# A change to a kernel

A Trainium2 kernel in raw Bass. Each change is traced through the code before it is run; then its result is given, and at the end why.

## The inputs

From the reference program:

~~~python
D_MODEL = 1024
BATCH = 1
SEQ = 1024
DEPTH = 1
D_CONV = D_MODEL
CONV_A_WIDTH = 31
D_RNN = 1536
N_RNN_HEADS = 16
RNN_HEAD_DIM = D_RNN // N_RNN_HEADS
CONV_B_WIDTH = 4
LRU_C = 8.0
D_FF = 4 * D_MODEL
EPS = 1e-6
SPLITS = (D_CONV, D_CONV, D_RNN, D_RNN, D_MODEL, D_MODEL)
D_IN = sum(SPLITS)
CHUNK = 64
GROUP_W = 512
N_GROUPS = 3
D_MIX = N_GROUPS * GROUP_W
H_A = 4
DH_A = GROUP_W // H_A
CONV_K = 4
POOL_WINDOWS = (2, 4, 8, 16)
N_POOL = len(POOL_WINDOWS)
DC_B = GROUP_W // N_POOL
H_C = 4
DH_C = GROUP_W // H_C
N_MEM = 256
_SIZES = (2 * GROUP_W, GROUP_W, GROUP_W, GROUP_W, 2 * H_A, GROUP_W, GROUP_W, GROUP_W, GROUP_W)
N_IN = sum(_SIZES)
_OFFS = tuple(int(v) for v in np.cumsum(_SIZES)[:-1])
_drawn_inputs = setup_inputs
def setup_inputs(seed=0):
    out = dict(first_inputs(seed))
    for name, value in second_inputs(seed + 1).items():
        if name != "x":
            out[name + "_2"] = value
    return out
def setup_inputs(seed=0):
    import zlib
    import numpy as np
    out = dict(_drawn_inputs(seed))
    spreads = {}
    factors = {'g_mix': 4.681,
     'conv_a_b': 3.622,
     'ln_g': 16.255,
     'ln_b': 26.858,
     'b_rg_a': 8.0,
     'b_rg_x': 8.0,
     'g_mlp': 3.041,
     'conv_b_2': 40.015,
     'mem_norm_g_2': 8.0,
     'mlstm_norm_g_2': 4.378,
     'pool_scale_2': 4.824}
    for name, (base, spread) in spreads.items():
        noise = np.random.default_rng([zlib.crc32(name.encode()), seed]).standard_normal(out[name].shape)
        drawn = base * np.exp(spread * noise) if base else spread * noise
        out[name] = __import__('jax').numpy.asarray(drawn.astype(out[name].dtype))
    for name, factor in factors.items():
        out[name] = (out[name] * factor).astype(out[name].dtype)
    return out
~~~

## The kernel

This version passes the check below. Parts that the changes do not touch are left out, as marked.

~~~python
import concourse.bass as bass
from concourse import mybir
from contextlib import ExitStack
F32 = mybir.dt.float32
F32R = mybir.dt.float32r
ALU = mybir.AluOpType
ACT = mybir.ActivationFunctionType
P = 128
HALF = 512
KB = 1024
SEQ = 1024
D = 1024
# ... lines 13 to 20 left out
NH = GROUP // HD
# ... lines 22 to 24 left out
NT = SEQ // P
DT = D // P
# ... lines 27 to 36 left out
ROWS = sum(n for _, n in PARAMS)
# ... lines 38 to 43 left out
NP, PAIR = NT // 2, 2 * P
PAD_A, PAD_B, PAD_C, PAD_U = TAPS_A - 1, TAPS_B - 1, TAPS_C - 1, 16
SCALE = float(HD) ** -0.5
class Points:
# ... lines 48 to 54 left out
    def up(self, sem, *points, by=1):
        self.count[sem] += by
        for point in points:
            assert not self.rehearsing or point not in self.known, point
            self.known[point] = (sem, self.count[sem])
        return self.sems[sem], by
    def at(self, *point):
        if self.rehearsing and point not in self.known:
            return next(iter(self.sems.values())), 0
        sem, value = self.known[point]
        return self.sems[sem], value
# ... lines 66 to 70 left out
    def wait_ge(self, sem, value):
        if self.past.get(id(sem), 0) < value:
            self.engine.wait_ge(sem, value)
            self.past[id(sem)] = value
# ... lines 75 to 83 left out
        before, self.names[i] = self.names[i], name
        return i, before
def build_program(nc, A, out):
    ctx = ExitStack()
    with ctx:
# ... lines 89 to 105 left out
        cut = lambda half: slice(half * HALF, (half + 1) * HALF)
        par = sb("par", "const", 0, [P, ROWS])
        parh = sb("parh", "const", 2048, [P, ROWS])
        ident = sb("ident", "const", 4096, [P, P])
        ones = sb("ones", "const", 4608, [P, 8])
# ... lines 111 to 121 left out
        ones_sq = sb("ones_sq", "const", 7040, [P, P])
# ... lines 123 to 128 left out
        banks = [ctx.enter_context(nc.psum_tensor(f"bank{i}", [P, HALF], F32)) for i in range(8)]
        mean_banks, sum_banks, stat_bank = banks[4:6], banks[6:8], banks[7]
        raw = [sb(f"raw{i}", "raw", 4096 * i, [P, 1024]) for i in range(2)]
        whi = [sb(f"whi{i}", "split", 8192 * i, [P, 1024], F32R) for i in range(3)]
        wlo = [sb(f"wlo{i}", "split", 8192 * i + 4096, [P, 1024], F32R) for i in range(3)]
# ... lines 134 to 136 left out
        blocks, number = [], {}
# ... lines 138 to 148 left out
        FIRST = [("xb", 0, 0), ("gb", 0, 0), ("gb", 0, 1)]
# ... lines 150 to 221 left out
        def weight_tiles(k):
            _, kt, cols = blocks[k]
            n = kt * cols
            return (raw[k % 2][:, 0:n], whi[k % 3][:, 0:n], wlo[k % 3][:, 0:n])
        def weight_views(k):
            _, kt, cols = blocks[k]
# ... lines 228 to 230 left out
        x_t = A["x_t"].rearrange("(j p) t -> p j t", p=P)
        x_in = sb("x_in", "y", 0, [P, DT, SEQ])
# ... lines 233 to 306 left out
        zc = sb("zc", "g", 12 * KB, [P, SEQ])
# ... lines 308 to 315 left out
        both = lambda p: slice(p * PAIR, (p + 1) * PAIR)
# ... lines 317 to 328 left out
        last_raw = sb("last_raw", "h", 48 * KB, [P, NH, PAIR])
        last_hi, last_lo = (sb(f"last_{n}", "h", 52 * KB + 4096 * m, [P, NH, PAIR], F32R) for m, n in enumerate(("hi", "lo")))
# ... lines 331 to 334 left out
        part = small[:, 120:120 + 2 * NT].rearrange("p (t c) -> p t c", c=2)
        flat2 = lambda t: t[:].rearrange("p h t -> p (h t)")
        out_rows = out.rearrange("b (t p) d -> p (b t) d", p=P)
# ... lines 338 to 344 stand in the diff
                    + [f"uc{j}" for j in range(KEPT)])
        signals = ["pe_done", "act_done", "dve_done", "pool_done", "w_hi_done", "w_lo_done"]
        points = Points({n: ctx.enter_context(nc.semaphore(n)) for n in signals}
                        | {f"{n}_landed": ctx.enter_context(nc.semaphore(f"{n}_landed")) for n in landings})
        up, at, now = points.up, points.at, points.now
        place = {}
        def sync(sp):
            w = Once(sp)
            loaded = [0]
            def landed(name, *point):
                return up(f"{name}_landed", *point, by=16)
            def ahead(k):
                while loaded[0] <= min(k + 1, last_block):
                    i = loaded[0]
                    loaded[0] += 1
                    pieces, kt, cols = blocks[i]
                    view = raw[i % 2][:, 0:kt * cols].rearrange("p (k c) -> p k c", k=kt)
                    if i >= 2:
                        w.wait_ge(*at("w", i - 2))
# ... lines 364 to 371 stand in the diff
                    if g:
                        w.wait_ge(*at("gate", g - 1, 2, n, 1))
                    pieces = list(gate_pieces(g, n))
                    for m, (dst, src) in enumerate(pieces):
# ... lines 376 to 384 stand in the diff
            ahead(1)
            for j in range(2, DT, 2):
                load_x(1, j)
            sp.dma_start(mask[:], A["mask"]).then_inc(*landed("mask", ("mask",)))
            ahead(number["xb", 0, 2] + 3)
            def spill(j):
                ahead(number["va", j + 2] + 1)
                w.wait_ge(*at("uc", j))
                sp.dma_start(uc_dram[j], u_in[j % 2][:, 0:SEQ]).then_inc(*landed(f"spill{j % 2}", ("spilled", j)))
# ... lines 394 to 401 left out
            for j in range(KEPT):
                w.wait_ge(*at("spilled", j))
                sp.dma_start(uc[j][:], uc_dram[j]).then_inc(*landed(f"uc{j}", ("reloaded", j)))
            ahead(number["ya", DT - 1] + 3)
            for j in range(DT):
                ahead(number["wo", j] + 2)
                for half in range(2):
# ... lines 409 to 413 left out
                    sp.dma_start(xcols[half][:], x_t[:, j, cut(half)]).then_inc(
                        *landed(f"xc{half}", ("xcols", j, half)))
            ahead(number["w1", FC - 1, DT - 1] + 2)
            w.wait_ge(*at("w1", FC - 1, DT - 1, 1))
            sp.dma_start(mem_in[:], A["mem_2"][0].rearrange("(t p) d -> p t d", p=P)).then_inc(*landed("mem", ("mem_in",)))
            w.wait_ge(*at("cleared"))
            for c0, col in ((0, Y_G), (32, Y_G + NH), (64, Y_G), (96, Y_G + NH)):
                sp.dma_start(gates_raw[:, :, c0:c0 + NH], gate_cols(col)).then_inc(
                    *landed("gates", *([("gates_in",)] if c0 == 96 else [])))
            sp.dma_start(rcnt[:], A["rcnt"]).then_inc(*landed("rcnt", ("rcnt",)))
            ahead(number["w2", FC - 1, DT - 1] + 2)
# ... lines 425 to 431 stand in the diff
            sp.dma_start(rows_dram[1], R(4)).then_inc(*landed("row_out"))
            sp.dma_start(mp_dram, mp4).then_inc(*landed("row_out", ("rows_out",)))
            w.wait_ge(*at("rows_out"))
            sp.dma_start(mprev[:].rearrange("p (h c) -> p h c", h=NH), mp_dram.partition_broadcast(P)).then_inc(
                *landed("mp", ("mprev",)))
            def load_maxima(c):
                tok = slice(c * P, (c + 1) * P)
                if c >= 2:
                    w.wait_ge(*at("den", c - 2))
                sp.dma_start(M_[c % 2][:], rows_dram[0, :, tok].partition_broadcast(P)).then_inc(*landed(f"mb{c % 2}", ("mb", c)))
            def load_floors(c):
                tok = slice(c * P, (c + 1) * P)
                if c >= 2:
                    w.wait_ge(*at("v2", c - 2))
                sp.dma_start(N_[c % 2][:], rows_dram[1, :, tok].partition_broadcast(P)).then_inc(*landed(f"nb{c % 2}", ("nb", c)))
            def store_gate(g):
                for half in range(2):
                    w.wait_ge(*at("za_gate", g, half))
                    sp.dma_start(sz_dram[g, :, cut(half)], work[0][:, cut(half)]).then_inc(*landed(f"sz_out{half}", ("sz_out", g, half)))
            def load_gate(p):
# ... lines 452 to 455 left out
                sp.dma_start(sz[:, 0:NH - 1, both(p)], sz_dram[0:NH - 1, :, both(p)].rearrange("h p t -> p h t")).then_inc(
                    *landed(f"sz_in{p}", ("sz", p)))
            def store(t):
                w.wait_ge(*at("x3", t))
                sp.dma_start(out_rows[:, t, :], x3[t % 4][:]).then_inc(*landed(f"out{t % 4}", ("stored", t)))
# ... lines 461 to 468 left out
            for c in range(NT):
# ... lines 470 to 474 left out
                if c == NH - 1:
                    w.wait_ge(*at("za", NH - 1, 1))
                    sp.dma_start(last_raw[:], w_out2[0:GROUP, 3 * PAIR:4 * PAIR].rearrange("(k p) c -> p k c", p=P)).then_inc(
                        *landed("last", ("last_raw",)))
                    sp.dma_start(grow[:], A["final_norm_g_2"].partition_broadcast(P)).then_inc(*landed("gain", ("gain",)))
# ... lines 480 to 490 left out
        def tensor(pe):
# ... lines 492 to 499 left out
            def three_products(target, left, right, start, point=None, stop=True):
# ... lines 501 to 504 left out
                if point:
                    last.then_inc(*up("pe_done", *point))
            def block_product(k, name, right, right_name, half, c=0, kt=DT, k0=0, stop=True, used=True):
                hi, lo = weight_views(k)
                b = bank(*name)
                w.wait_ge(*at("w", k))
                cs = slice(c * P, (c + 1) * P)
                for n in range(kt):
                    w.wait_ge(*at(f"{right_name}_lo", k0 + n, half))
                    point = [name] + ([("used", k)] if used else []) if n == kt - 1 else None
                    three_products(b[:], (hi[:, n, cs], lo[:, n, cs]),
# ... lines 516 to 524 left out
            def spread(column, half, name, b=None):
# ... lines 526 to 530 left out
                last.then_inc(*up("pe_done", (name, half)))
            def x_sums(half):
                b = bank("x_sums", half)
                w.wait_ge(*at("x_total", DT - 1, half))
                for q in range(4):
                    last = pe.matmul(b[:, q:q + 1], x_total[half][:, q * P:(q + 1) * P], ones[:, 0:1], start=True, stop=True)
                last.then_inc(*up("pe_done", ("x_sum", half)))
            def x_spread(half):
                w.wait_ge(*at("ident"))
                w.wait_ge(*at(f"x{half}"))
                spread(0, half, "x_scale")
# ... lines 542 to 554 stand in the diff
                rows_ = [a for a, cc in PAIRS if cc == c]
                for n in range(2):
                    w.wait_ge(*at("gate_w", g, n))
                    for half in range(2):
# ... lines 559 to 561 left out
                            last = pe.matmul(b[:], gate_w[n][:, PAIRS.index((a, c)), :], v[a][:, cut(half)], start=m == 0,
                                             stop=m == len(rows_) - 1)
                        last.then_inc(*up("pe_done", ("gate", g, c, n, half)))
# ... lines 565 to 576 stand in the diff
            for g in range(NG):
                for t in range(1 if g else 2, GT):
                    block(("gb", g, t), h, "h")
# ... lines 580 to 601 left out
            def mean_sum(half):
                w.wait_ge(*at("uc_total", DT - 1, half))
                w.wait_ge(*at("free", *sum_users[half]))
                pe.matmul(mean_banks[half][:], ones_sq[:], uc_total[:, cut(half)], start=True, stop=True).then_inc(
                    *up("pe_done", ("mean_sum", half)))
            def var_sum(half):
                w.wait_ge(*at("sq_total", DT - 1, half))
                w.wait_ge(*at("free", *sum_users[2 + half]))
                pe.matmul(sum_banks[half][:], ones_sq[:], sq_total[:, cut(half)], start=True, stop=True).then_inc(
                    *up("pe_done", ("var_sum", half)))
# ... lines 612 to 630 left out
            def x1_sum(half):
                w.wait_ge(*at("square_total", DT - 1, half))
                pe.matmul(sum_banks[half][:], ones_sq[:], squares[half][:], start=True, stop=True, skip_group_check=True).then_inc(
# ... lines 634 to 637 left out
            def stat_sums(half):
# ... lines 639 to 643 left out
                last.then_inc(*up("pe_done", ("stat", half)))
            def turn_memory(j):
# ... lines 646 to 650 left out
                turned.then_inc(*up("pe_done", ("mem_turned", j)))
            def key_block(c):
                k, b = number["kv", c], bank("kv", c)
                hi, lo = weight_views(k)
# ... lines 655 to 659 left out
            def value_block(c, value_banks):
                k = number["kv", c]
                hi, lo = weight_views(k)
# ... lines 663 to 690 left out
            def tiles_together(keys, half, right, right_name, middle=None):
                together = [bank(*key, half) for key in keys]
                for n in range(DT):
# ... lines 694 to 696 left out
                    for key, b in zip(keys, together):
                        if key == ("gates",):
# ... lines 699 to 702 left out
                            if n == DT - 1:
                                last.then_inc(*up("pe_done", (*key, half)))
                            continue
                        hi, lo = weight_views(number[key])
# ... lines 707 to 724 left out
            def pool_product(g):
                k = number["pw", g]
                hi, lo = weight_views(k)
# ... lines 728 to 742 left out
            last.then_inc(*up("pe_done", ("x_turned",)))
# ... lines 744 to 749 left out
            for g in range(NH):
                for tp in range(NT // 2):
# ... lines 752 to 757 left out
                    last.then_inc(*up("pe_done", ("scores", g, tp)))
                block(("zc", g), h3, "h3")
                for tp in range(NT // 2):
# ... lines 761 to 765 left out
                    last.then_inc(*up("pe_done", ("pt_turned", g, tp)))
                if g + 1 < NH:
                    block(("qc", g + 1), h3, "h3")
                for half in range(2):
# ... lines 770 to 774 left out
                    last.then_inc(*up("pe_done", ("read_out", g, half)))
# ... lines 776 to 779 left out
            def turn_values(g):
                w.wait_ge(*at("v_copy", g, 1))
                for half in range(2):
# ... lines 783 to 785 left out
                    last.then_inc(*up("pe_done", ("v_turned", g, half)))
# ... lines 787 to 793 left out
            def front(c):
# ... lines 795 to 799 left out
                last.then_inc(*up("pe_done", ("qk_scores", c)))
                if c < NT - 1:
# ... lines 802 to 804 left out
                    last.then_inc(*up("pe_done", ("k_turned", c)))
            def back(c):
# ... lines 807 to 818 left out
                last.then_inc(*up("pe_done", ("num", c)))
# ... lines 820 to 825 left out
                last.then_inc(*up("pe_done", ("den", c)))
# ... lines 827 to 836 left out
                last.then_inc(*up("pe_done", ("kv_chunk", c)))
            def head_var(c):
# ... lines 839 to 841 left out
                pe.matmul(b[:], mean_sq[:], flat2(D_[c % 2]), start=True, stop=True).then_inc(*up("pe_done", ("head_var", c)))
            def multiply_out(t):
                half, tok, own = t // 4, slice(t * P, (t + 1) * P), slice((t % 2) * P, (t % 2 + 1) * P)
                for m in range(2):
                    b = bank("oa", t, m)
                    w.wait_ge(*at("ya_lo", t))
                    for c in (2 * m, 2 * m + 1):
                        if c < 3:
                            k = number["oa", c]
                            w.wait_ge(*at("w", k))
                            hi, lo = weight_views(k)
                        else:
                            w.wait_ge(*at("last_lo"))
                            hi, lo = last_hi, last_lo
                        for g in range(NH):
                            three_products(b[:, (c % 2) * PAIR:(c % 2 + 1) * PAIR],
                                           (ya_hi[:, t // 2, g, own], ya_lo[:, g, tok]), (hi[:, g, :], lo[:, g, :]),
# ... lines 859 to 863 left out
                    last.then_inc(*up("pe_done", ("oa", t, m)))
# ... lines 865 to 883 left out
        def scalar(act):
            w = Once(act)
            split = [0]
            def ahead(k):
                while split[0] <= min(k, last_block):
                    i = split[0]
                    split[0] += 1
                    raw_, hi, _ = weight_tiles(i)
                    w.wait_ge(*at("raw", i))
# ... lines 893 to 898 stand in the diff
                return banks[place[name]]
            def split_hi(name, hi, source, scale=1.0):
                act.activation(hi, source, ACT.Copy, scale=scale).then_inc(*did(name))
            def root(columns, name):
# ... lines 903 to 915 stand in the diff
                for j in tiles:
                    w.wait_ge(*at("x_z", j, half))
                    w.wait_ge(*at(*FIRST[2], half))
# ... lines 919 to 934 stand in the diff
            for j in range(DT):
                x_square(j, 1)
            def xb_tile(g, t, halves=(0, 1)):
                j = g * GT + t
                for half in halves:
                    w.wait_ge(*(at("scaled", "xb", g, t, half) if ("xb", g, t) in FIRST else at("xb", g, t, half)))
# ... lines 941 to 945 left out
            def gb_tile(g, t, halves=(0, 1)):
                j = g * GT + t
                for half in halves:
                    w.wait_ge(*(at("scaled", "gb", g, t, half) if ("gb", g, t) in FIRST else at("gb", g, t, half)))
# ... lines 950 to 959 left out
                elif g:
# ... lines 961 to 1025 left out
            w.wait_ge(*at("par"))
# ... lines 1027 to 1219 left out
            def gate_rows(half):
# ... lines 1221 to 1226 left out
                for r0 in (0, 32):
                    act.activation(row[4][r0:r0 + NH, cut(half)], b[64 + r0:64 + r0 + NH, :], ACT.Copy).then_inc(
                        *did(*([("low_gates", half), ("free", "gates", half)] if r0 else [])))
            def u_tile(g, half):
                w.wait_ge(*at("u", g, half))
                w.wait_ge(*(at("pooled_lo", g - 1) if g else at("u_clear")))
                act.activation(uw[0][:, PAD_U + half * HALF:PAD_U + (half + 1) * HALF], bank("u", g, half)[:], ACT.Copy).then_inc(
# ... lines 1234 to 1261 left out
            for g in range(NH):
# ... lines 1263 to 1271 left out
                if g == 0:
                    w.wait_ge(*at("gates_sum", 1))
                    act.activation(R(2), row[1][32:32 + NH, :], ACT.Copy).then_inc(*did(("f_row",)))
# ... lines 1275 to 1282 left out
            def qc_tile(g):
                ahead(number["qc", g] + 2)
                for half in range(2):
                    w.wait_ge(*at("qc", g, half))
                    w.wait_ge(*(at("scores", g - 1, NT // 2 - 1) if g else at("yp_product", NH - 1, 1)))
                    act.activation(qc[:, cut(half)], bank("qc", g, half)[:], ACT.Copy).then_inc(
                        *did(("qc_copy", g, half), ("free", "qc", g, half)))
            qc_tile(0)
            for g in range(NH):
# ... lines 1292 to 1302 left out
                for half in range(2):
                    w.wait_ge(*at("zc", g, half))
                    w.wait_ge(*(at("zc_gate", g - 1, half) if g else at("yp_product", NH - 1, 1)))
                    act.activation(tmp2[half][:], bank("zc", g, half)[:], ACT.Tanh, scale=0.5).then_inc(*did(("zc_tanh", g, half)))
                for tp in range(NT // 2):
# ... lines 1308 to 1310 left out
                    act.activation(pt[:, :, tp * 2 * P:(tp + 1) * 2 * P], bank("pt", g, tp)[:].rearrange("p (m t) -> p m t", m=NM),
                                   ACT.Copy).then_inc(*did(("pt", g, tp), ("free", "pt", g, tp)))
# ... lines 1313 to 1323 left out
            for j in range(2 * NH):
                to = (q_all if j < NH else k_all)[:, j % NH, :]
                ahead(number["qk", j] + 2)
                for half in range(2):
                    w.wait_ge(*at("qk", j, half))
                    w.wait_ge(*(at("qk_conv", j - 1) if j else at("qk_pad")))
                    act.activation(work[0][:, PAD_C + half * HALF:PAD_C + (half + 1) * HALF], bank("qk", j, half)[:], ACT.Copy).then_inc(
# ... lines 1331 to 1334 left out
            for g in range(NH):
                ahead(number["v", g] + 2)
                for half in range(2):
# ... lines 1338 to 1342 left out
                    act.activation(work[g % 2][:, cut(half)], bank("v", g, half)[:], ACT.Copy).then_inc(
# ... lines 1344 to 1402 left out
            def split_heads(tiles):
                tok, p = slice(tiles[0] * P, (tiles[-1] + 1) * P), tiles[0] // 2
                own = slice(tiles[0] % 2 * P, (tiles[-1] % 2 + 1) * P)
                w.wait_ge(*at("heads", tiles[-1]))
                w.wait_ge(*at("za", NH - 1, 1))
                split_hi(("ya_hi", tiles[-1]), ya_hi[:, p, :, own], o_all[:, :, tok])
            def multiply_out(t):
                for m in range(2):
# ... lines 1411 to 1414 left out
                    act.activation(x3[t % 4][:, m * HALF:(m + 1) * HALF], b[:], ACT.Copy).then_inc(*did(("x3_copy", t, m)))
                    w.wait_ge(*now("act_done"))
                    act.activation(b[:], b[:], ACT.Square, accum_out=part[:, t, m:m + 1]).then_inc(
# ... lines 1418 to 1423 left out
            for c in range(NT):
# ... lines 1425 to 1427 left out
                    floors(NT - 1)
                back(c)
# ... lines 1430 to 1438 stand in the diff
                if c == 3:
                    ahead(last_block)
                if c in (6, 7):
# ... lines 1442 to 1447 stand in the diff
                    heads_root([c])
            split_heads([6])
            root(slice(0, 2), "out0")
            multiply_out(4)
            split_heads([7])
            root(slice(2, 4), "out2")
            multiply_out(5)
            root(slice(4, 6), "out4")
            multiply_out(6)
            root(slice(6, 7), "out6")
            multiply_out(7)
            root(slice(7, 8), "out7")
        def vector(dve):
            w = Once(dve)
            split = [0]
            def ahead(k):
                while split[0] <= min(k, last_block):
                    i = split[0]
                    split[0] += 1
                    raw_, hi, lo = weight_tiles(i)
                    w.wait_ge(*at("w_hi", i))
# ... lines 1469 to 1474 stand in the diff
                w.wait_ge(*now("dve_done"))
            def bank(*name):
                return banks[place[name]]
            def split_lo(name, lo, value, hi, *more):
                dve.tensor_tensor(lo, value, hi.bitcast(F32), ALU.subtract).then_inc(*did(name, *more))
            def scaled_lo(name, lo, value, scale, hi, *more):
                dve.scalar_tensor_tensor(lo, value, scale, hi.bitcast(F32), ALU.mult, ALU.subtract).then_inc(*did(name, *more))
# ... lines 1482 to 1487 left out
            dve.memset(ones[:], 1.0).then_inc(*did())
            dve.memset(ones_sq[:], 1.0).then_inc(*did(("ones",)))
# ... lines 1490 to 1493 left out
            def x_tiles(half, *tiles):
                for j in tiles:
                    w.wait_ge(*at("xg_hi", j, half))
                    scaled_lo(("xg_lo", j, half), h[1][j][:, cut(half)], x_in[:, j, cut(half)], C("g_mix", j), h[0][j][:, cut(half)])
            def x_totals(half, *tiles):
                total = x_total[half]
                for j in tiles:
                    w.wait_ge(*at("x_square", j, half))
                    own()
                    dve.tensor_tensor(total[:], x_sq[0][:] if j == 1 else total[:], x_sq[j][:], ALU.add).then_inc(
                        *did(("x_total", j, half)))
            def x_factors(half):
                columns = slice(half * 4, half * 4 + 4)
                w.wait_ge(*at("x_sum", half))
                dve.tensor_scalar(stat[:, columns], bank("x_sums", half)[:, 0:4], 1.0 / D, EPS, ALU.mult, ALU.add).then_inc(
                    *did((f"x{half}_mean",), ("free", "x_sums", half)))
# ... lines 1510 to 1518 left out
            def h_low(j, half):
                w.wait_ge(*at("h_hi", j, half))
                split_lo(("h_lo", j, half), h[1][j][:, cut(half)], x_z[j % 4][:], h[0][j][:, cut(half)])
            def h_tiles(half, *tiles):
                for j in tiles:
                    if half or j >= 4:
                        w.wait_ge(*(at("h_lo", j - 4, half) if j >= 4 else at("h_lo", j + 4, 0)))
                    dve.scalar_tensor_tensor(x_z[j % 4][:], x_in[:, j, cut(half)], C("g_mix", j), x_total[half][:], ALU.mult,
                                             ALU.mult).then_inc(*did(("x_z", j, half)))
                    if j:
# ... lines 1529 to 1546 stand in the diff
            for key in FIRST:
                scaled(key, 0)
            h_tiles(0, 0, 1)
# ... lines 1550 to 1556 left out
            for key in FIRST:
# ... lines 1558 to 1608 left out
            def taps(n):
                n *= 1.75
                while n > 0 and tap[0] < started[0]:
# ... lines 1612 to 1618 left out
                    elif s > LAST:
# ... lines 1620 to 1622 left out
                        elif s == LAST + 2:
                            dve.tensor_tensor(both_[:], both_[:], evens[:, 1:HALF + 1], ALU.subtract).then_inc(*did())
                        else:
                            dve.tensor_tensor(out_[:, 1::2], both_[:], odds[:], ALU.subtract).then_inc(*did(("uc", j)))
# ... lines 1627 to 1647 left out
            def yb_blocks(g):
                for c4 in range(4):
                    for c in range(2):
                        for half in range(2):
# ... lines 1652 to 1654 left out
                            points_ = [("yb_sum", g, j, half), ("free", "yb", g, c4, c, half)]
                            if g == 0:
                                dve.tensor_copy(to, b[:]).then_inc(*did(*points_))
                            else:
                                w.wait_ge(*at("yb_sum", g - 1, j, half))
                                dve.tensor_tensor(to, to, b[:], ALU.add).then_inc(*did(*points_))
# ... lines 1661 to 2006 left out
            def gate_sums():
# ... lines 2008 to 2010 left out
                dve.scalar_tensor_tensor(R(2), R(2), 0.0, R(3), ALU.min, ALU.subtract).then_inc(*did())
# ... lines 2012 to 2017 left out
                dve.tensor_tensor(R(0), R(0), R(3), ALU.subtract).then_inc(*did(("x_row",)))
            def gate_maxima():
                dve.memset(R(4), BIG).then_inc(*did())
                own()
                dve.memset(chunks(4)[:, :, 0:1], -BIG).then_inc(*did())
                own()
                dve.tensor_tensor_scan(R(2), R(4), R(0), -BIG, ALU.min, ALU.max).then_inc(*did())
                own()
                dve.tensor_tensor_scan(mm4, chunks(2)[:, :, P - 1], chunks(3)[:, :, P - 1], 0.0, ALU.max, ALU.add).then_inc(*did())
                dve.memset(mp4, 0.0).then_inc(*did())
                own()
                dve.tensor_copy(mp4[:, 1:NT], mm4[:, 0:NT - 1]).then_inc(*did())
                own()
                dve.tensor_tensor(chunks(1), chunks(2), mp4.unsqueeze(2).broadcast_to([NH, NT, P]), ALU.max).then_inc(*did(("m_row",)))
                own()
                dve.scalar_tensor_tensor(R(4), R(3), -1.0, R(1), ALU.mult, ALU.subtract).then_inc(*did(("nb_row",)))
            def silu2(to, scratch, b, points_):
                dve.scalar_tensor_tensor(to, scratch, 1.0, b, ALU.add, ALU.mult).then_inc(*did(*points_))
# ... lines 2036 to 2045 left out
            def pooled(g):
                window = WINDOWS[g]
                src, step, first = 0, 1, 1
                w.wait_ge(*at("u_copy", g, 1))
                own()
                while step < window:
# ... lines 2052 to 2055 left out
                    src, step = dst, step * 2
# ... lines 2057 to 2061 left out
                dve.scalar_tensor_tensor(uw[src][:, PAD_U:], uw[src][:, PAD_U:], 1.0 / window, uw[0][:, PAD_U:], ALU.mult,
                                         ALU.subtract).then_inc(*did(("pooled", g)))
# ... lines 2064 to 2071 left out
            def yp_tile(g):
                for half in range(2):
# ... lines 2074 to 2081 left out
                    split_lo(("yp_lo", g, half), yp[1][g][:, cut(half)], t[:], yp[0][g][:, cut(half)])
# ... lines 2083 to 2106 left out
            for half in range(2):
                b = bank("y1_scale", half)
                w.wait_ge(*at("y1_scale", half))
                for j in range(DT):
# ... lines 2111 to 2117 stand in the diff
                    scores = bank("scores", g, tp)[:].rearrange("p (q m) -> p q m", q=2)
                    top, total = small[:, 100 + 4 * tp:102 + 4 * tp], small[:, 102 + 4 * tp:104 + 4 * tp]
                    w.wait_ge(*at("scores", g, tp))
# ... lines 2121 to 2126 left out
                    dve.reciprocal(total, total).then_inc(*did())
                    own()
                    for q in range(2):
# ... lines 2130 to 2135 stand in the diff
                        w.wait_ge(*at("yc_product", g - 1, 1))
                    silu2(zc[:, cut(half)], tmp2[half][:], bank("zc", g, half)[:], [("zc_gate", g, half), ("free", "zc", g, half)])
                for half in range(2):
# ... lines 2139 to 2142 left out
                    dve.scalar_tensor_tensor(t[:], b[:], 0.5, zc[:, cut(half)], ALU.mult, ALU.mult).then_inc(
                        *did(("yc_product", g, half), ("free", "read_out", g, half)))
                    w.wait_ge(*at("yc_hi", g, half))
                    split_lo(("yc_lo", g, half), yc[1][g][:, cut(half)], t[:], yc[0][g][:, cut(half)])
# ... lines 2147 to 2174 left out
            def arguments(c):
# ... lines 2176 to 2178 left out
                if c < NT - 1:
                    dve.tensor_tensor(w_view[:, :, c], xc_view[:, :, c], ends_, ALU.subtract).then_inc(*did(("w_arg", c)))
                if 0 < c < NT - 1:
                    w.wait_ge(*at("mprev"))
                    dve.tensor_tensor(a_view[:, :, c], mp_view[:, :, c], ends_, ALU.subtract).then_inc(*did(("a_arg", c)))
# ... lines 2184 to 2186 left out
                dve.tensor_tensor(D_[n][:], mask[:].unsqueeze(1).broadcast_to([P, NH, P]), M_[n][:], ALU.subtract).then_inc(
# ... lines 2188 to 2238 left out
            def norm_rows(tiles):
                columns = slice(tiles[0], tiles[-1] + 1)
                w.wait_ge(*at("x3_square", tiles[-1], 1))
                dve.tensor_tensor(stat[:, columns], part[:, columns, 0], part[:, columns, 1], ALU.add).then_inc(*did())
# ... lines 2243 to 2258 left out
            def scale_heads(tiles):
                tok, p = slice(tiles[0] * P, (tiles[-1] + 1) * P), tiles[0] // 2
# ... lines 2261 to 2268 left out
            def last_head(tiles):
                tok = slice(tiles[0] * P, (tiles[-1] + 1) * P)
                view = o_all[:, NH - 1, tok]
                w.wait_ge(*at("za_gate", NH - 1, 1))
                own()
                dve.tensor_tensor(view, view, work[0][:, tok], ALU.mult).then_inc(*did(("heads", tiles[-1])))
            def low_heads(tiles):
                tok, p = slice(tiles[0] * P, (tiles[-1] + 1) * P), tiles[0] // 2
                own_ = slice(tiles[0] % 2 * P, (tiles[-1] % 2 + 1) * P)
                ov = o_all[:, :, tok]
                w.wait_ge(*at("ya_hi", tiles[-1]))
                split_lo(("ya_lo", tiles[0]), ya_lo[:, :, tok], ov, ya_hi[:, p, :, own_], *([("ya_lo", tiles[1])] if tiles[1:] else []))
# ... lines 2281 to 2287 left out
            for c in range(NT):
                back(c)
                if c == 3:
                    heads_inverse(1, 1)
# ... lines 2292 to 2300 stand in the diff
                    heads_inverse(3, 3)
                    gate_heads([2, 3])
                if c == 7:
# ... lines 2304 to 2312 left out
                    heads_inverse(c - 2, c - 1)
                if c == 6:
                    heads_inverse(4, 5)
# ... lines 2316 to 2321 stand in the diff
            heads_inverse(7, 7)
            gate_heads([7])
# ... lines 2324 to 2327 left out
        def gpsimd(pool):
            w = Once(pool)
            for n in range(2):
                pool.memset(gate_w[n][:], 0.0).then_inc(*up("pool_done", ("gate_w_clear", n)))
            w.wait_ge(*at("w1", FC - 1, DT - 1, 1))
            pool.memset(gates_raw[:], 0.0).then_inc(*up("pool_done", ("cleared",)))
# ... lines 2334 to 2342 left out
def kernel(**inputs):
# ... lines 2344 to 2349 left out
    rcnt = np.ones((P, 16 * NH), np.float32)
# ... lines 2351 to 2359 left out
    for name, a in [*inputs.items(), *constants.items()]:
        a = np.ascontiguousarray(a)
        arrays[f"in_{name}"] = a
        A[name] = nc.dram_tensor(f"in_{name}", a.shape, mybir.dt.from_np(a.dtype), kind="ExternalInput").ap()
# ... lines 2364 to 2367 left out
~~~

## The check

Each version is built for the chip and then run in the instruction-level simulator with its race detector on. The run must end, and the outputs must be finite and agree with the reference within bounds. A version can fail by a data race, a semaphore race, a deadlock, NaN or inf, wrong values, a read of memory that it has not written, or a refusal by the build. The simulator fills memory that was never written with NaN and refuses most reads of bytes that still belong to an earlier tile.

## Change 1, to the kernel above

~~~diff
--- before.py
+++ after.py
@@ -338,7 +338,7 @@
         SA_AT_SILU = [(0, 2), (0, 6), (1, 1)]
         by_half = [(j, half) for half in range(2) for j in range(DT)]
         add_keys = {"yb": GT, "ob": NH, "oc": NH}
-        landings = (["par", "gain_in"] + [f"x{half}_{j}" for half in range(2) for j in range(0, DT, 2)] + ["raw0", "raw1"]
+        landings = (["par", "gain_in"] + [f"x{half}_{j}" for half in range(2) for j in range(DT)] + ["raw0", "raw1"]
                     + ["ident", "mask", "gate0", "gate1", "xc0", "xc1", "mem", "gates", "bias", "rcnt", "row_out", "mp", "last", "gain"]
                     + [f"{n}{i}" for n in ("mb", "nb") for i in range(2)] + [f"sz_in{p}" for p in range(NP)]
                     + ["sz_out0", "sz_out1"] + [f"out{n}" for n in range(4)] + [ "spill0", "spill1"]
@@ -364,8 +364,14 @@
                     for n, ((c0, c1), src) in enumerate(pieces):
                         point = [("raw", i)] if n == len(pieces) - 1 else []
                         sp.dma_start(view[:, :, c0:c1], src).then_inc(*landed(f"raw{i % 2}", *point))
-            def load_x(half, j):
-                sp.dma_start(x_in[:, j:j + 2, cut(half)], x_t[:, j:j + 2, cut(half)]).then_inc(*landed(f"x{half}_{j}", ("x_in", j, half)))
+            def load_x(half, j, n=2):
+                points_ = [("x_in", j + m, half) for m in range(n)]
+                sp.dma_start(x_in[:, j:j + n, cut(half)], x_t[:, j:j + n, cut(half)]).then_inc(*landed(f"x{half}_{j}", *points_))
+            def load_part(i, part):
+                loaded[0] = 2
+                ks, ((_, src),) = slice(part * DT // 2, (part + 1) * DT // 2), blocks[i][0]
+                view = raw[i][:].rearrange("p (k c) -> p k c", k=DT)
+                sp.dma_start(view[:, ks, :], src[:, ks, :]).then_inc(*landed(f"raw{i}", ("raw", i) if part else ("raw", i, 0)))
             def load_gates(g):
                 for n in range(2):
                     w.wait_ge(*at("gate_w_clear", n))
@@ -376,9 +382,11 @@
                         point = [("gate_w", g, n)] if m == len(pieces) - 1 else []
                         sp.dma_start(dst, src).then_inc(*landed(f"gate{n}", *point))
             sp.dma_start(par[:, 0:DT], A["par"][:, 0:DT]).then_inc(*landed("gain_in", ("g_mix",)))
-            for j in range(0, DT, 2):
+            for j in range(4):
+                load_x(0, j, 1)
+                load_part(j % 2, j // 2)
+            for j in range(4, DT, 2):
                 load_x(0, j)
-                ahead(0)
             sp.dma_start(ident[:], A["ident"]).then_inc(*landed("ident", ("ident",)))
             sp.dma_start(par[:, DT:], A["par"][:, DT:]).then_inc(*landed("par", ("par_in",)))
             load_x(1, 0)
@@ -425,7 +433,7 @@
             sp.dma_start(bias[0:NH, 0:1], A["b_gates_2"][:, 0:NH].rearrange("l n -> n l")).then_inc(*landed("bias"))
             sp.dma_start(bias[32:32 + NH, 0:1], A["b_gates_2"][:, NH:2 * NH].rearrange("l n -> n l")).then_inc(
                 *landed("bias", ("bias",)))
-            ahead(number["zc", 0])
+            ahead(number["zc", 0] + 2)
             w.wait_ge(*at("m_row"))
             sp.dma_start(rows_dram[0], R(1)).then_inc(*landed("row_out"))
             w.wait_ge(*at("nb_row"))
@@ -542,13 +550,13 @@
             def x_blocks(keys, half, between=None, right_name="xg"):
                 together = [bank(*key, half) for key in keys]
                 for n in range(DT):
-                    if n == 2 and between:
+                    if n == 5 and between:
                         between(half)
                     w.wait_ge(*at(f"{right_name}_lo", n, half))
                     for key, b in zip(keys, together):
                         k = number[key]
                         hi, lo = weight_views(k)
-                        w.wait_ge(*at("w", k))
+                        w.wait_ge(*(at("w", k, 0) if k < 2 and n < DT // 2 else at("w", k)))
                         point = [(*key, half)] + ([("used", k)] if half else []) if n == DT - 1 else None
                         three_products(b[:], (hi[:, n, :], lo[:, n, :]), (h[0][n][:, cut(half)], h[1][n][:, cut(half)]), n == 0, point)
             def gate_tile(g, c):
@@ -565,12 +573,15 @@
             def conv_blocks(j):
                 block(("va", j), h, "h")
                 block(("ga", j), h, "h")
+            w.wait_ge(*at("ones"))
+            for _ in range(16):
+                pe.matmul(banks[7][:, 0:P], ones_sq[:], ones_sq[:], start=True, stop=True)
             x_blocks(FIRST[:2], 0)
             x_blocks(FIRST[2:], 0, x_sums)
+            x_blocks(FIRST[:1], 1)
             x_spread(0)
-            x_blocks(FIRST[:1], 1)
-            x_blocks(FIRST[1:2], 1, x_sums)
-            x_blocks(FIRST[2:], 1)
+            x_blocks(FIRST[1:2], 1)
+            x_blocks(FIRST[2:], 1, x_sums)
             x_spread(1)
             for half in range(2):
                 x_blocks([("xb", 0, t) for t in range(1, GT)], half, right_name="h")
@@ -893,6 +904,12 @@
                     if i >= 3:
                         w.wait_ge(*at("used", i - 3))
                     act.activation(hi, raw_, ACT.Copy).then_inc(*up("w_hi_done", ("w_hi", i)))
+            def first_part(i, part):
+                split[0] = 2
+                raw_, hi, _ = weight_tiles(i)
+                w.wait_ge(*(at("raw", i) if part else at("raw", i, 0)))
+                act.activation(hi[:, cut(part)], raw_[:, cut(part)], ACT.Copy).then_inc(
+                    *up("w_hi_done", ("w_hi", i) if part else ("w_hi", i, 0)))
             def did(*point):
                 return up("act_done", *point)
             def bank(*name):
@@ -903,13 +920,13 @@
                 w.wait_ge(*at(f"{name}_mean"))
                 act.activation(stat[:, columns], stat[:, columns], ACT.Sqrt).then_inc(*did((f"{name}_root",)))
             def x_square(j, half):
-                w.wait_ge(*at("x_in", j // 2 * 2, half))
+                w.wait_ge(*at("x_in", j, half))
                 if half:
                     w.wait_ge(*at("x_total", max(j, 1), 0))
                 act.activation(x_sq[j][:], x_in[:, j, cut(half)], ACT.Square).then_inc(*did(("x_square", j, half)))
             def x_tiles(half, *tiles):
                 for j in tiles:
-                    w.wait_ge(*at("x_in", j // 2 * 2, half))
+                    w.wait_ge(*at("x_in", j, half))
                     w.wait_ge(*at("g_mix"))
                     split_hi(("xg_hi", j, half), h[0][j][:, cut(half)], x_in[:, j, cut(half)], C("g_mix", j))
             def h_tiles(half, *tiles):
@@ -919,16 +936,15 @@
                     split_hi(("h_hi", j, half), h[0][j][:, cut(half)], x_z[j % 4][:])
             w.wait_ge(*at("ones"))
             act.activation(small[:, 0:8], ones[:], ACT.Sqrt).then_inc(*did(("table",)))
-            x_tiles(0, 0, 1)
-            ahead(0)
-            x_tiles(0, 2, 3)
-            ahead(1)
+            for j in range(4):
+                x_tiles(0, j)
+                first_part(j % 2, j // 2)
             x_tiles(0, 4, 5)
-            for j in range(4):
+            for j in range(3):
                 x_square(j, 0)
             x_tiles(0, 6, 7)
             ahead(2)
-            for j in range(4, DT):
+            for j in range(3, DT):
                 x_square(j, 0)
             x_tiles(1, *range(DT))
             root(slice(0, 4), "x0")
@@ -1430,9 +1446,6 @@
                 if c < NH:
                     za_tile(c)
                 else:
-                    if c == NH:
-                        w.wait_ge(*at("last_raw"))
-                        split_hi(("last_hi",), last_hi[:], last_raw[:])
                     multiply_out(c - NH)
                 if c in (3, 5):
                     split_heads([c - 3, c - 2])
@@ -1442,6 +1455,9 @@
                     split_heads([c - 2])
                 if c + 2 < NT:
                     front(c + 2)
+                if c == 3:
+                    w.wait_ge(*at("last_raw"))
+                    split_hi(("last_hi",), last_hi[:], last_raw[:])
                 if c in (1, 3, 5):
                     heads_root([c - 1, c])
                 if c in (6, 7):
@@ -1469,6 +1485,12 @@
                     if i >= 3:
                         w.wait_ge(*at("used", i - 3))
                     dve.tensor_tensor(lo, raw_, hi.bitcast(F32), ALU.subtract).then_inc(*up("w_lo_done", ("w", i)))
+            def first_part(i, part):
+                split[0] = 2
+                raw_, hi, lo = (t[:, cut(part)] for t in weight_tiles(i))
+                w.wait_ge(*(at("w_hi", i) if part else at("w_hi", i, 0)))
+                dve.tensor_tensor(lo, raw_, hi.bitcast(F32), ALU.subtract).then_inc(
+                    *up("w_lo_done", ("w", i) if part else ("w", i, 0)))
             def did(*point):
                 return up("dve_done", *point)
             def own():
@@ -1529,18 +1551,17 @@
                         h_low(j - 1, half)
                 if DT - 1 in tiles:
                     h_low(DT - 1, half)
-            x_tiles(0, 0, 1)
-            ahead(0)
-            x_tiles(0, 2, 3)
-            ahead(1)
+            for j in range(4):
+                x_tiles(0, j)
+                first_part(j % 2, j // 2)
             x_tiles(0, 4, 5)
-            x_totals(0, 1, 2, 3)
+            x_totals(0, 1, 2)
             x_tiles(0, 6, 7)
             ahead(2)
+            x_totals(0, *range(3, DT))
+            x_tiles(1, *range(DT))
             w.wait_ge(*at("par_in"))
             dve.tensor_scalar(parh[:], par[:], 0.5, None, ALU.mult).then_inc(*did(("par",)))
-            x_totals(0, 4, 5, 6, 7)
-            x_tiles(1, *range(DT))
             x_factors(0)
             x_totals(1, *range(1, DT))
             x_scale(0)
@@ -2111,7 +2132,6 @@
                     dve.scalar_tensor_tensor(y1[j][:, cut(half)], x1[j][:, cut(half)], C("g_final", j), b[:], ALU.mult,
                                              ALU.mult).then_inc(*did(("y1_start", j, half), *([("free", "y1_scale", half)] if j == DT - 1 else [])))
             add_blocks("ob", "y1_start")
-            gate_maxima()
             for g in range(NH):
                 ahead(number["qc", g] + 2)
                 for tp in range(NT // 2):
@@ -2130,6 +2150,8 @@
                         dve.tensor_scalar(pr[tp][:, q, :], pr[tp][:, q, :], total[:, q:q + 1], None, ALU.mult).then_inc(
                             *did(*([("pr", g, tp)] if q else [])))
                 ahead(number["zc", g] + 2)
+                if g == 0:
+                    gate_maxima()
                 for half in range(2):
                     w.wait_ge(*at("zc_tanh", g, half))
                     if g:
@@ -2292,9 +2314,6 @@
                     scale_heads([0, 1])
                 if c < NH:
                     za_tile(c)
-                elif c == NH:
-                    w.wait_ge(*at("last_hi"))
-                    split_lo(("last_lo",), last_lo[:], last_raw[:], last_hi[:])
                 if c == 3:
                     last_head([0, 1])
                 if c == 5:
@@ -2316,6 +2335,9 @@
                     gate_heads([4])
                 if c + 2 < NT:
                     weights(c + 2)
+                if c == 3:
+                    w.wait_ge(*at("last_hi"))
+                    split_lo(("last_lo",), last_lo[:], last_raw[:], last_hi[:])
             heads_inverse(6, 6)
             gate_heads([6])
             norm_rows([0, 1])
~~~

### Trace

1. Inventory, in diff order.
 - `landings`: x semaphores for every j, 16 names instead of 8.
 - SP helpers: `load_x` takes a width. The new `load_part(i, part)` writes half of `raw[i]` and raises `raw{i}_landed`.
 - SP start: four single x tiles, each followed by a part, replace the `ahead(0)` calls.
 - SP later: `ahead(number["zc", 0] + 2)` before `m_row`.
 - PE: `between` moves from n == 2 to n == 5. Blocks 0 and 1 wait on `("w", k, 0)` for n < 4. Sixteen warm-up matmuls go into `banks[7]`, and `x_spread(0)` and the second `x_sums` move.
 - ACT: `first_part` writes half of `whi`. `x_in` points are per tile, squares are split 3/5, and the `last_hi` split moves to c == 3.
 - DVE: `first_part` writes half of `wlo`. The totals, `parh`, `gate_maxima` and `last_lo` move.

2. Semaphore count and names. The visible landings grow by 8, and the total stays below the 256 on the core, of which some are reserved. Half 1 calls `load_x(1, j)` with n=2, giving points j and j+1 on `x1_j`. Half 0 calls it with n=1 for j=0..3 and n=2 for 4 and 6. Every `("x_in", j, half)` is therefore set exactly once. `x1_1`, `x1_3` and the like stay unused, which is harmless.

3. Shapes of the parts. `raw[i][:]` is 1024 wide, and k=8 gives 128 columns per k. Part 0 is ks 0..3 and part 1 is ks 4..7, that is columns 0..511 and 512..1023. `cut(part)` names the same columns. PE reads `hi[:, n, :]` for n=0..3 after `("w", k, 0)` and for n=4..7 after `("w", k)`, so the halves match. The unpacking `((_, src),)` needs one piece per block; the lines that build `blocks` are left out.

4. Semaphore values of the parts. SP runs j=0..3:
 - j=0: `load_x(0,0,1)`, `load_part(0,0)`: `raw0_landed` +16, point ("raw",0,0) = 16.
 - j=1: `load_part(1,0)`: `raw1_landed` +16, ("raw",1,0) = 16.
 - j=2: `load_part(0,1)`: `raw0_landed` +16, ("raw",0) = 32.
 - j=3: `load_part(1,1)`: `raw1_landed` +16, ("raw",1) = 32.
 Does SP wait between the two parts of one block? `load_part` contains no `wait_ge`, and neither does `load_x`. The loop body holds only those two calls, so both DMAs on `raw0_landed` can be in flight together.

5. Who waits on the middle value? ACT's `first_part(0, 0)` does `w.wait_ge(*(at("raw", i) if part else at("raw", i, 0)))`, that is `raw0_landed >= 16`, and then reads `raw[0][:, 0:512]`. The count reaches 16 from up to 16 engines' separate increments. The Trainium skill's DMA page says two DMAs in flight on one semaphore can let a wait pass before the first has landed, because the second's early completions fill the count. It also says that issue on one queue does not order completion. For HWDGE it adds that an issuing sequencer posts 16 − k at once. So some increments of `load_part(0,1)` can meet the wait meant for `load_part(0,0)`.

6. Does another edge order them? For the second part to be held until the first has landed, SP would have to wait on something after ACT's first read. Its neighbours `load_x(0, 1, 1)` and `load_x(0, 2, 1)` do not wait. The x tiles have their own semaphores, so ACT's `x_tiles(0, 0)` wait on `x0_0` says nothing about raw. Nothing closes it. The same holds for `raw1_landed` with parts at j=1 and j=3.

7. Do the printed older loads have the same form? The multi-piece block load puts a point only on `n == len(pieces) - 1`, and the next load on that semaphore first waits `at("w", i - 2)`. The gates, bias and row_out DMAs mark only the last. The spills, x columns and maxima alternate semaphores, and `load_maxima(c)` waits `den` of c−2. So a middle value with a second DMA outstanding is new here.

8. Can the start deadlock? DVE's `x_totals(0, 1, 2)` needs squares 0..2, which ACT issues before `ahead(2)`. Block 2 reaches `raw[0]` after SP waits ("w",0), which DVE gives in `first_part(0, 1)` before its own `ahead(2)`. Squares 3..7 follow on ACT, and DVE adds them after `ahead(2)`. PE's `x_sums(0)` at n=5 needs `x_total` 7, which does not depend on that PE block. PE then runs block `FIRST[:1]` at half 1, needing `xg_lo` half 1, which `x_tiles(1, ...)` gives before `x_factors(0)`. `x_spread(0)` follows and releases `x_scale(0)`. `x_totals(1)` needs only ACT squares. No cycle appears in these lines.

9. Warm-up. `ones_sq` is written before the point ("ones",), and PE waits on it. The matmuls have `start=True` and are never read. Later users of bank 7 are on PE first, and order among TensorE instructions keeps the writes in issue order.

10. `gate_maxima` against SP. SP now loads to zc0+3 before `m_row`, the last load waiting ("w", zc0+1). DVE runs `ahead(number["zc", 0] + 2)` at g=0 before `gate_maxima()`, so that point is given first. ACT's split of zc0+2 needs `used` of zc0−1, which comes from earlier PE work. No cycle is found. The layout of the row buffers is left out.

11. `last_hi`/`last_lo`. SP issues `last_raw` at c == 3 after `za` (3, 1). ACT waits `last_raw` after `front(5)`, and DVE waits `last_hi` after `weights(5)`. PE's `multiply_out` still waits `last_lo`. The order is consistent in the printed lines, though SP's lines 470 to 474 are left out.

12. Weighing. The one fault found is the wait of 16 on `raw0_landed` and `raw1_landed`, which increments of two unordered DMAs can meet. It stands at the very start of the kernel. Stale or NaN data in `raw` would be its consequence, but the semaphore itself is the first thing a race detector should meet. The remaining doubt is the unprinted `blocks` pieces and whether the detector takes same-queue DMAs as ordered, which the Trainium skill contradicts. The forecast is a semaphore race.

Verdict before the run: it fails with a semaphore race (chance of passing: 8 in 100).

### Result

The version failed with a semaphore race.

~~~text
SemaphoreRace: Activation (I-12322) waits for semaphore $124 raw0_landed >= 16, which can be met by SP (I-345) (incremented it to 16) and also by SP (I-349) (incremented it to 32): on hardware the wait may pass after either.
~~~

## Trying a fix

Steps 4 to 6 found it: SP (I-345) and SP (I-349) are the two parts of block 0, unordered on `raw0_landed`, so Activation's wait for 16 can be met by either. `raw1_landed` has the same slip. Each first part needs its own semaphore.

~~~diff
--- before.py
+++ after.py
@@ -339,5 +339,5 @@
         by_half = [(j, half) for half in range(2) for j in range(DT)]
         add_keys = {"yb": GT, "ob": NH, "oc": NH}
-        landings = (["par", "gain_in"] + [f"x{half}_{j}" for half in range(2) for j in range(DT)] + ["raw0", "raw1"]
+        landings = (["par", "gain_in"] + [f"x{half}_{j}" for half in range(2) for j in range(DT)] + ["raw0", "raw1", "part0", "part1"]
                     + ["ident", "mask", "gate0", "gate1", "xc0", "xc1", "mem", "gates", "bias", "rcnt", "row_out", "mp", "last", "gain"]
                     + [f"{n}{i}" for n in ("mb", "nb") for i in range(2)] + [f"sz_in{p}" for p in range(NP)]
@@ -372,5 +372,6 @@
                 ks, ((_, src),) = slice(part * DT // 2, (part + 1) * DT // 2), blocks[i][0]
                 view = raw[i][:].rearrange("p (k c) -> p k c", k=DT)
-                sp.dma_start(view[:, ks, :], src[:, ks, :]).then_inc(*landed(f"raw{i}", ("raw", i) if part else ("raw", i, 0)))
+                sp.dma_start(view[:, ks, :], src[:, ks, :]).then_inc(
+                    *(landed(f"raw{i}", ("raw", i)) if part else landed(f"part{i}", ("raw", i, 0))))
             def load_gates(g):
                 for n in range(2):
~~~

The first parts raise `part0_landed` and `part1_landed` once each, to 16. The second parts alone take `raw0_landed` and `raw1_landed` to 16, and the next load on either waits for `("w", i - 2)`. ACT waits for both parts in turn, so no data goes unguarded. Two more semaphores stay below the 256 on the core, of which some are reserved. The main risk is a later fault in the moved bank, row or `last_hi` work that this race hid; the printed lines show none. Chance of passing: 83 in 100.

The patched version passed the check.

The run confirms that the patch cures the fault: the race is gone and nothing else shows, in the check only, as the patched version was not run on a chip. Each first part counts on its own semaphore and no wait is added, so both parts may still be in flight together. It gives up two more semaphores and no part of the change. "Each first part needs its own semaphore" is too strict: an SP wait before each second part would also cure it, at the price of that overlap.

## Why change 1 failed

For a wait for at least a count, an increment that it did not count is safe when ordered after the wait, or after the increments that it counted. The second part's increments are ordered after neither. The result shows this, and the rule on DMAs in flight that step 5 takes from the Trainium skill's DMA page agrees. Before the change, `ahead` gave a point only to the last piece of a block, and waited on `at("w", i - 2)` before it reused the semaphore. A chip would be exposed too: that page reports stale data read this way on trn2, gone once each in-flight buffer had its own semaphore. This kernel on a chip: not run.

The trace in hindsight. Steps 4 to 6 decided it, and they hold but for one sentence of step 6, which says that SP would have to wait on something after ACT's first read: a wait by SP for the first part's own 16 increments would be enough. The result settles the doubt in step 12 for these two DMAs of one queue: the detector does not take their increments as ordered. The one-piece unpacking left open in step 3 built, since the run reached ACT's wait. Step 2's total rested partly on a value left out of the print, `KEPT`, and steps 10 and 11 rested on left-out row layouts and SP lines; the patched version keeps those changes, adds two semaphores and passes the check. The stale or NaN data of step 12 was not observed.

To carry over. When one DMA load is split into parts so that a consumer can start on the first, check whether the parts share a semaphore with no wait between them: a wait for the middle value can be met by the later part's increments, so give each in-flight part its own semaphore, or make the issuing engine wait for the first part before it issues the next.
